# A change to a kernel

A Trainium2 kernel in Tile for eight cores. Each change is traced through the code before it is run; then its result is given, and at the end why.

## The inputs

From the reference program:

~~~python
D_MODEL = 1024
BATCH = 1
SEQ = 256
DEPTH = 2
CTX_LEN = 256
GRID_W = 64
HEAD_DIM = 64
ROPE_BASE = 10000.0
Q_BLOCK = 128
EPS = 1e-6
N_MOD = 9
N_BRANCH = 4
BRANCH_W = D_MODEL // 2
A_Q_HEADS = BRANCH_W // HEAD_DIM
A_KV_HEADS = 2
A_GROUP = A_Q_HEADS // A_KV_HEADS
B_CH = BRANCH_W
CONV_W = 31
C_HEADS = BRANCH_W // (2 * HEAD_DIM)
C_V_DIM = 2 * HEAD_DIM
D_GROUPS = 4
D_GROUP_CH = BRANCH_W // D_GROUPS
D_FF = 256 * ((8 * D_MODEL // 3 + 255) // 256)
ATTN_SCALE = HEAD_DIM ** -0.5
IN_SIZES = (A_Q_HEADS * HEAD_DIM, A_KV_HEADS * HEAD_DIM, A_KV_HEADS * HEAD_DIM,
            2 * B_CH,
            C_HEADS * 2 * HEAD_DIM, C_HEADS * 2 * HEAD_DIM, C_HEADS * C_V_DIM,
            D_GROUPS * D_GROUP_CH,
            N_BRANCH * D_MODEL)
IN_COLS = sum(IN_SIZES)
kernel_name = 'hybrid_prefix_dit_block'
_drawn_inputs = setup_float32
def setup_float32(seed: int = 0) -> dict:
    key = jax.random.key(0)
    ks = jax.random.split(key, 21)
    def nrm(k, shape, scale):
        return jax.random.normal(k, shape, jnp.float32) * scale
    return {
        'x': nrm(ks[0], (BATCH, SEQ, D_MODEL), 1.0),
        'c': nrm(ks[1], (BATCH, D_MODEL), 1.0),
        'ctx': nrm(ks[2], (BATCH, CTX_LEN, D_MODEL), 1.0),
        'c_ctx': nrm(ks[3], (D_MODEL,), 1.0),
        'ada_w': nrm(ks[4], (DEPTH, D_MODEL, N_MOD * D_MODEL), 0.5 * D_MODEL ** -0.5),
        'ada_b': nrm(ks[5], (DEPTH, N_MOD * D_MODEL), 0.01),
        'norm_g': 1.0 + nrm(ks[6], (DEPTH, 3, D_MODEL), 0.02),
        'ffn_w1': nrm(ks[7], (DEPTH, 2, D_MODEL, D_FF), D_MODEL ** -0.5),
        'ffn_w3': nrm(ks[8], (DEPTH, 2, D_MODEL, D_FF), D_MODEL ** -0.5),
        'ffn_w2': nrm(ks[9], (DEPTH, 2, D_FF, D_MODEL), D_FF ** -0.5),
        'w_in': nrm(ks[10], (DEPTH, D_MODEL, IN_COLS), D_MODEL ** -0.5),
        'qk_norm_a': 1.0 + nrm(ks[11], (DEPTH, 2, HEAD_DIM), 0.02),
        'conv_w': nrm(ks[12], (DEPTH, CONV_W, B_CH), CONV_W ** -0.5),
        'conv_b': nrm(ks[13], (DEPTH, B_CH), 0.01),
        'conv_ln_g': 1.0 + nrm(ks[14], (DEPTH, B_CH), 0.02),
        'conv_ln_b': nrm(ks[15], (DEPTH, B_CH), 0.01),
        'diff_lam': nrm(ks[16], (DEPTH, 4, HEAD_DIM), 0.1),
        'diff_subln_g': 1.0 + nrm(ks[17], (DEPTH, C_V_DIM), 0.02),
        'w_branch': nrm(ks[18], (DEPTH, N_BRANCH, BRANCH_W, D_MODEL), BRANCH_W ** -0.5),
        'w_out': nrm(ks[19], (DEPTH, D_MODEL, D_MODEL), D_MODEL ** -0.5),
        'final_g': 1.0 + nrm(ks[20], (D_MODEL,), 0.02),
    }
def setup_float32(seed=0):
    import zlib
    import numpy as np
    out = dict(_drawn_inputs(seed))
    spreads = {}
    factors = {'ada_b': 3.831,
     'norm_g': 6.366,
     'qk_norm_a': 8.0,
     'conv_b': 30.493,
     'conv_ln_g': 31.728,
     'conv_ln_b': 60.013,
     'diff_lam': 3.535,
     'diff_subln_g': 27.154,
     'final_g': 8.793}
    for name, (base, spread) in spreads.items():
        noise = np.random.default_rng([zlib.crc32(name.encode()), seed]).standard_normal(out[name].shape)
        drawn = base * np.exp(spread * noise) if base else spread * noise
        out[name] = jnp.asarray(drawn.astype(out[name].dtype))
    for name, factor in factors.items():
        out[name] = (out[name] * factor).astype(out[name].dtype)
    return out
def setup_inputs():
    return {k: jnp.asarray(v).astype(jnp.bfloat16) for k, v in setup_float32(0).items()}
~~~

## The kernel

This version passes the check below. Parts that the changes do not touch are left out, as marked.

~~~python
import math
import ml_dtypes
import numpy as np
import concourse.bass as bass
from concourse import mybir
from concourse.kernels.custom_comms import mesh
AF = mybir.ActivationFunctionType
OP = mybir.AluOpType
AX = mybir.AxisListType
BF = mybir.dt.bfloat16
F16 = mybir.dt.float16
F32 = mybir.dt.float32
I32 = mybir.dt.int32
SYNC = mybir.DependencyInfo(mybir.DependencyClass.Sync, mybir.DependencyReason.DATA)
RG = [list(range(8))]
EIGHT = ("core_a", "core_b", "hbm")
EPS = 1e-6
class _Event:
    def __init__(self):
        self.done, self.t = False, 0.0
    def set(self, t):
        self.done, self.t = True, t
class _Thread:
    def __init__(self, gen, prio, t):
        self.gen, self.prio, self.t = gen, prio, t
        self.need, self.end = None, _Event()
class _Order:
# ... lines 28 to 30 left out
        self.threads, self.cur = [], None
        self.banks = [0.0] * self.BANKS
    def spawn(self, gen, prio=None):
        th = _Thread(gen, self.cur.prio if prio is None else prio, self.cur.t if self.cur else 0.0)
        self._step(th)
        if not th.end.done:
            self.threads.append(th)
        return th.end
    def _step(self, th):
        old, self.cur = self.cur, th
# ... lines 41 to 44 left out
        self.cur = old
    def cost(self, e, d, lat=0.08):
        th = self.cur
        st = max(th.t, self.free[e])
        self.free[e] = st + d
        th.t = st + d + (0.0 if e == "P" else lat)
    def fill(self, gap):
        n = int(min(gap, 4.0) / 0.27)
        for _ in range(n):
            self.keep_warm()
        self.free["P"] += 0.27 * n
    def run(self):
        while self.threads:
            best = None
            for th in self.threads:
                n = th.need
                if isinstance(n, _Event):
                    if not n.done:
                        continue
                    st = max(th.t, n.t)
                elif n == "bank":
                    if len(self.banks) <= (0 if th.prio < 3 else 2):
                        continue
                    st = max(th.t, min(self.banks))
                else:
                    st = max(th.t, self.free[n])
# ... lines 71 to 74 left out
            _, th, st = best
# ... lines 76 to 112 left out
def _tables():
# ... lines 114 to 126 left out
    row, col = (t // 64).astype(np.float32), (t % 64).astype(np.float32)
# ... lines 128 to 133 left out
    C, S = np.cos(a) / np.sqrt(128), np.sin(a) / np.sqrt(128)
    dc = np.zeros((128, 2, 128))
    for half in range(2):
# ... lines 137 to 142 left out
def kernel(tc, ins, outs):
# ... lines 144 to 152 left out
    hi = np.float32(EPS).astype(ml_dtypes.bfloat16)
# ... lines 154 to 156 left out
    es = contextlib.ExitStack()
    with es:
        cst = es.enter_context(tc.sbuf_pool(name="cst", bufs=1))
        wff = es.enter_context(tc.sbuf_pool(name="wff", bufs=2))
        wad = es.enter_context(tc.sbuf_pool(name="wad", bufs=2))
        wmx = es.enter_context(tc.sbuf_pool(name="wmx", bufs=2))
# ... lines 163 to 165 left out
        order = _Order()
        spawn, cost = order.spawn, order.cost
        V = _Eng(order, "V", nc.vector, 0.07, 0.00104)
        A = _Eng(order, "A", nc.scalar, 0.14, 0.00064)
        warm = pswarm.tile([128, 512], F32, name="warm")
        def keep_warm():
            nc.tensor.matmul(warm[:], ident, c16[:].rearrange("p a f -> p (a f)"), start=True, stop=True)
        order.keep_warm = keep_warm
        def bank():
            return psp.tile([128, 512], F32, name="ps")
        def ps():
            yield "bank"
# ... lines 178 to 187 stand in the diff
            yield
        dma = nc.sync.dma_start
        chain = []
        def wdma(out, in_, depth=2):
            i = nc.sync.dma_start(out=out, in_=in_)
            if len(chain) >= depth:
                tc.add_manual_dep(i.ins, chain[-depth].ins.name, SYNC, reason="weight pacing")
            chain.append(i)
        def bc(v):
            return v.unsqueeze(2).broadcast_to([128, 8, 32])
# ... lines 198 to 205 stand in the diff
        ada = {}
        def load_ada(l, j):
            t = wad.tile([128, 3072], BF, name="ada")
            for a in range(3):
                o = j * 3072 + a * 1024
# ... lines 211 to 219 stand in the diff
        dma(out=pA[0:72], in_=ins["ada_b"][0].rearrange("(r f) -> r f", f=128))
        dma(out=pA[72:120], in_=ins["norm_g"].rearrange("a b (r f) -> (a b r) f", f=128))
        dma(out=pA[120:128], in_=ins["final_g"].rearrange("(r f) -> r f", f=128))
        eps2 = cst.tile([2, 2, 256], BF, name="eps2")
        dma(out=eps2[:], in_=ep_d[:])
# ... lines 225 to 229 left out
        def load_ffn(l, i):
            w13 = wff.tile([128, 8, 2, 352], BF, name="w13")
            w2 = wff.tile([128, 3, 1024], BF, name="w2")
# ... lines 233 to 243 left out
        def sm(**kw):
            small.append(lambda: dma(**kw))
        sm(out=pB[0:72], in_=ins["ada_b"][1].rearrange("(r f) -> r f", f=128))
        sm(out=pB[72:74], in_=ins["qk_norm_a"].rearrange("a b f -> a (b f)"))
        sm(out=pB[74:76], in_=ins["diff_subln_g"][:, :])
        for i, nm in enumerate(("conv_b", "conv_ln_g", "conv_ln_b")):
            sm(out=pB[76 + 2 * i:78 + 2 * i, 0:64], in_=ins[nm][:, :])
        for l in range(2):
            cw = ins["conv_w"][l]
# ... lines 253 to 259 stand in the diff
        sm(out=cs[:], in_=cs_d[:])
        csh = cst.tile([128, 2, 128], F32, name="csh")
        sm(out=csh[:], in_=cs_d[:, :, bass.ds((pid % 2) * 128, 128)])
        dct = cst.tile([128, 128], F16, name="dct")
        sm(out=dct[:], in_=dc_d[:, bass.ds(pid % 2, 1), :].rearrange("p a f -> p (a f)"))
        dtt = cst.tile([128, 2, 2, 256], F16, name="dtt")
        sm(out=dtt[:], in_=dt_d[:])
        cb = cst.tile([1, 2, 64], BF, name="cb")
        sm(out=cb[:], in_=ins["conv_b"].rearrange("(o l) f -> o l f", o=1))
        mixw = {}
        def load_mix(l):
# ... lines 271 to 273 left out
            def part(start, n):
                nonlocal o
                wdma(out=w[:, :, o:o + n], in_=s[:, :, bass.ds(start, n)])
# ... lines 277 to 282 left out
            part((pid // 2) * 128 + 2816, 128)
            part(pid * 64, 64)
            part((pid // 4) * 64 + 512, 64)
# ... lines 286 to 305 stand in the diff
        PAR, MOD, NT, KV, DG, LAM, SG, hgb, yps, EV = {}, {}, {}, {}, {}, {}, {}, {}, {}, {}
        H = {s: cst.tile([128, 256], F32, name=f"h{s}") for s in (0, 1)}
        sil = cst.tile([128, 2], F32, name="silc")
        sc4 = cst.tile([128, 2, 2], F16, name="sc4")
        parT = cst.tile([128, 128], F32, name="parT")
        par2 = cst.tile([128, 128], F32, name="par2")
        GQ = cst.tile([128, 2], F32, name="gq")
        for s in (0, 1):
            yps[s] = cst.tile([128, 288], F16, name=f"yp{s}")
            nc.gpsimd.memset(yps[s][:], 0.0)
        def setup_a():
            yield from A.activation(sil[:], ccol[:], AF.Tanh, scale=0.5)
            yield from V.scalar_tensor_tensor(sil[:], sil[:], 1.0, ccol[:], OP.add, OP.mult)
            yield from V.tensor_scalar(sil[:], sil[:], 0.5, None, OP.mult)
            yield from V.tensor_copy(sc4[:, :, 0], sil[:])
            yield from V.tensor_tensor(sc4[:, :, 1], sil[:], sc4[:, :, 0], OP.subtract)
        def setup_x():
            p = yield from ps()
# ... lines 324 to 333 stand in the diff
            rel()
        def setup_b():
            p = yield from ps()
            yield "P"
            mm(p[:, 0:128], pB[:], ident, start=True, stop=True)
# ... lines 339 to 347 stand in the diff
            yield from V.tensor_reduce(sm_[:], pr[:], AX.X, OP.add)
            ex = act.tile([128, 2], F32, name="lex")
            yield from A.activation(ex[:], sm_[:], AF.Exp)
            lam = cst.tile([128, 1], F32, name=f"lam{l}")
# ... lines 352 to 357 stand in the diff
            hg = cst.tile([64, 2], F32, name=f"hg{l}")
# ... lines 359 to 366 stand in the diff
                    dg[:, j:j + 4], idt[:].unsqueeze(1).broadcast_to([128, 4, 64]), 0.5,
                    par2[:, 82 + 16 * l + j:86 + 16 * l + j].unsqueeze(2).broadcast_to([128, 4, 64]), OP.mult, OP.mult)
            DG[l] = dg
        def mods(l, j):
            t = ada[l, j]
            p = yield from ps()
# ... lines 373 to 377 left out
            yield from V.tensor_reduce(mine[:], p[:, 0:96].rearrange("p (f b) -> p f b", b=2), AX.X, OP.add)
            rel()
            ev = act.tile([128, 8, 48], F32, name="mev", bufs=1)
            mesh.tile_mesh_allgather_device(tc, ev[:], mine[:], "R p f -> S p R f", replica_groups=RG, stream="m")
            yield from wait(3.2 if (l, j) == (0, 0) else 5.5)
            red = act.tile([128, 3, 8, 2], F32, name="mred")
            yield from V.tensor_reduce(red[:].rearrange("p a b c -> p (a b c)"), ev[:].rearrange("p r f -> p f r"), AX.X, OP.add)
# ... lines 385 to 391 stand in the diff
            MOD[l, j] = m
        def rsqrt(v, P, N, tag, bufs):
            y = act.tile([P, N], F32, name="rqa", tag=tag, bufs=bufs)
            yield from V.tensor_scalar(y[:].bitcast(I32), v.bitcast(I32), -0.5, 1597463007.0, OP.mult, OP.add)
            a = act.tile([P, N], F32, name="rqt", tag=tag, bufs=bufs)
            yield from V.tensor_tensor(a[:], y[:], y[:], OP.mult)
            yield from V.tensor_tensor(a[:], a[:], v, OP.mult)
            q = act.tile([P, N], F32, name="rqb", tag=tag, bufs=bufs)
            yield from V.scalar_tensor_tensor(q[:], a[:], -10.0 / 3, a[:], OP.add, OP.mult)
# ... lines 401 to 407 stand in the diff
            for k in range(8):
                mm(p[:, 0:32], ones, sq[:, k * 32:(k + 1) * 32], start=(k == 0), stop=False)
            mm(p[:, 0:32], eps2[:, 0, 0:128], eps2[:, 1, 0:32], start=False, stop=True)
            r = yield from rsqrt(p[:, 0:32], 128, 32, "rq32", 8)
            rel()
            return r
        def norm_ag(s, l, j):
# ... lines 415 to 426 stand in the diff
            mesh.tile_mesh_allgather_device(tc, nt[:], n16[:], "R p f -> S p R f", replica_groups=RG, stream=f"s{s}")
            NT[s] = nt[:].rearrange("p r (c t) -> p r c t", t=32)
            yield from wait(3.4)
# ... lines 430 to 448 stand in the diff
                yield from A.activation(o, i, AF.Copy, scale=g)
            else:
                yield from V.tensor_scalar(o, i, g, None, OP.mult)
        def evac2(send, p, d, s, l, j):
# ... lines 453 to 458 stand in the diff
            yield EV["mod", l, 2 * i]
            w13, w2 = ffw[l, i]
            nt = NT[s]
            hh = act.tile([128, 3, 256], F16, name=f"hh{s}", bufs=1)
            def post(m, p):
                M = MS[m]
                st = act.tile([128, 256], F32, name="fsil", tag="t1k", bufs=10)
                yield from A.activation(st[0:M], p[0:M, 0:256], AF.Tanh, scale=0.5)
                yield from V.scalar_tensor_tensor(st[0:M], st[0:M], 1.0, p[0:M, 0:256], OP.add, OP.mult)
                yield from V.tensor_tensor(hh[0:M, m, :], st[0:M], p[0:M, 256:512], OP.mult)
                rel()
            ends = []
            for m in range(3):
                M = MS[m]
                p = yield from ps()
                for g in range(2):
                    yield "P"
                    for k in range(8):
                        mm(p[0:M, g * 256:(g + 1) * 256], w13[:, k, g, m * 128:m * 128 + M], nt[:, :, k, :],
                           start=(k == 0), stop=(k == 7))
# ... lines 479 to 500 stand in the diff
            nt = NT[s]
            p = yield from ps()
# ... lines 503 to 506 left out
            yield from A.activation(th[:], p[64:128, 0:256], AF.Tanh, scale=0.5)
            yp = yps[s]
            yield from V.scalar_tensor_tensor(yp[0:64, 15:271], th[:], 1.0, p[0:64, 0:256], OP.add, OP.mult)
# ... lines 510 to 519 left out
            st = act.tile([128, 2, 2], F32, name="cst2", bufs=2)
# ... lines 521 to 525 left out
            ev = act.tile([128, 8, 4], F32, name="cev", bufs=2)
# ... lines 527 to 529 left out
            yield from wait(2.6)
# ... lines 531 to 541 left out
            xn = act.tile([128, 2, 64], F16, name="cxn")
            for t in range(2):
                yield from A.activation(xn[:, t, :], yc[:, t * 64:(t + 1) * 64], AF.Identity, scale=rs[:, t:t + 1], bias=nm[:, t:t + 1])
            p = yield from ps()
            yield "P"
            for t in range(2):
                mm(p[0:64, t * 128:(t + 1) * 128], xn[:, t, :], ident, start=True, stop=True)
            th2 = act.tile([64, 256], F32, name="cth2", tag="t1k", bufs=10)
            u = act.tile([64, 256], F32, name="cu", tag="t1k", bufs=10)
# ... lines 551 to 569 stand in the diff
            t1 = act.tile([128, n], F32, name="rt1" + tag, tag="t1k", bufs=10)
            t2 = act.tile([128, n], F32, name="rt2" + tag, tag="t1k", bufs=10)
            yield from V.tensor_tensor(t1[:], src, cst_[:, 0, :], OP.mult)
            yield from V.tensor_tensor(t2[:], p2[:, 0:n], cst_[:, 1, :], OP.mult)
            rel()
            return t1, t2
        def kv_tiles(l):
            if l not in KV:
                ka = act.tile([64, 512], F16, name="ka", bufs=1)
# ... lines 579 to 582 left out
        def values(s, l):
            w = mixw[l][0]
            nt = NT[s]
            _, _, v = kv_tiles(l)
            p = yield from ps()
            for t in range(2):
                yield "P"
                for k in range(8):
                    for q in range(4):
                        mm(p[q * 32:q * 32 + 32, t * 192:(t + 1) * 192], nt[:, t * 4 + q, k, :],
                           w[:, k, OVA:OVA + 192], quarter=True, start=(k == 0), stop=(k == 7), tile_position=(0, q * 32))
            yield from A.copy(v[:, 2 * s:2 * s + 2, :].rearrange("p a f -> p (a f)"), p[:, 0:384])
            rel()
        def gqa_qk(s, l, queries, box):
            w = mixw[l][0]
            nt = NT[s]
            ka, _, _ = kv_tiles(l)
            so = s * 256
            p = yield from ps()
# ... lines 602 to 608 stand in the diff
            mm(p2[:, 0:256], blk, sq[:], start=True, stop=False)
            mm(p2[:, 0:256], eps2[:, 0, 0:128], eps2[:, 1, :], start=False, stop=True)
            rs = yield from rsqrt(p2[:, 0:256], 128, 256, "t1k", 10)
            rel()
            yield EV["const", l]
            gq = GQ[:, l:l + 1]
            if queries:
                qa = act.tile([64, 256], F16, name=f"qa{s}", bufs=1)
                box["qa"] = qa
# ... lines 618 to 629 left out
        def diff_k(s, l):
# ... lines 631 to 633 left out
            _, kc, _ = kv_tiles(l)
# ... lines 635 to 648 left out
        def diff_q(s, l, box):
# ... lines 650 to 660 left out
            if s == 0:
                t1, t2 = yield from rope(src, 128, csh, lo, "q")
                rel()
                yield from V.tensor_tensor(t1[:], t1[:], t2[:], OP.add)
                src = t1[:]
            yield from split((qc[:, 0, :], qc[:, 1, :]), src, lo)
            if s == 1:
                rel()
        def fourier(s, l, Y):
            w = mixw[l][0]
            nt = NT[s]
            p = yield from ps()
# ... lines 673 to 686 stand in the diff
            yield "P"
            for half in range(2):
                n = 0
                for t in range(2):
                    for a in range(2):
# ... lines 692 to 698 stand in the diff
            nt = NT[s]
            for n in range(0, 4, 2):
                p = yield from ps()
# ... lines 702 to 706 left out
                yield from A.activation(gt[:, n:n + 2, :].rearrange("p a f -> p (a f)"), p[:], AF.Tanh, scale=0.5)
                rel()
        def softmax(p, nk):
# ... lines 710 to 716 stand in the diff
            return e, sm_
        def diag(sc, k=None):
            d = act.tile([128, 128], F16, name="sdg", bufs=6)
            yield from V.tensor_scalar(d[:], ident, sc, k, OP.mult, *([OP.mult] if k else []))
            return d
        def attend_c(s, l, box, Y):
            qc = box["qc"]
            _, kc, v = KV[l]
            k0 = 0 if s == 0 else 256
            nk = 512 - k0
# ... lines 727 to 729 left out
            def one(a):
# ... lines 731 to 738 left out
                if a == 1:
                    yield EV["const", l]
                    yield from V.tensor_tensor(sm_[:], sm_[:], LAM[l][:], OP.mult)
                got[a] = e, (yield from diag(sm_[:]))
            x0 = spawn(one(0))
            yield from one(1)
            yield x0
            p = yield from ps()
            yield "P"
            for t in range(nt_):
# ... lines 749 to 762 stand in the diff
            yield from A.copy(o16[:], p[:, 0:128])
            rel()
            yield from V.tensor_scalar(ms[:], ms[:], 1.0 / 128, EPS, OP.mult, OP.add)
            rs = yield from rsqrt(ms[:], 128, 1, "rq1", 8)
            d = yield from diag(rs[:], 0.375)
# ... lines 768 to 774 stand in the diff
            ka, _, v = KV[l]
            k0 = 0 if s == 0 else 256
            nk = 512 - k0
            nt_ = nk // 128
            p = yield from ps()
            yield "P"
            mm(p[:, 0:nk], qa[:, a * 128:a * 128 + 128], ka[:, k0:512], start=True, stop=True)
            e, sm_ = yield from softmax(p[:, 0:nk], nk)
            rel()
            d = yield from diag(sm_[:])
            p = yield from ps()
            yield "P"
# ... lines 787 to 793 stand in the diff
            yield "P"
# ... lines 795 to 857 stand in the diff
            b = 3.5 if s else 1.5
            lead = 1
            parts = [spawn(gqa_qk(s, l, q, box), lead), spawn(diff_k(s, l), lead)]
            if q:
                parts.append(spawn(diff_q(s, l, box), lead + 0.5 * s))
            parts.append(spawn(values(s, l), lead))
            if q:
# ... lines 865 to 870 stand in the diff
            if not q:
                return
# ... lines 873 to 882 stand in the diff
                EV["mod", l, j] = _Event()
# ... lines 884 to 890 stand in the diff
            h = H[0]
            ha = act.tile([128, 256], F32, name="nha", tag="t1k", bufs=10)
            r = spawn(rstd_of_ev(h, rs_ := []))
            yield from V.scalar_tensor_tensor(b3(ha[:]), b3(h[:]), 0.375, bc(parT[:, 120:128]), OP.mult, OP.mult)
            yield r
            n16 = act.tile([128, 256], F16, name="n16")
            yield from V.tensor_tensor(b3(n16[:]), b3(ha[:]), rs_[0][:].unsqueeze(1).broadcast_to([128, 8, 32]), OP.mult)
            p = yield from ps()
            yield "P"
            for c in range(8):
# ... lines 901 to 910 stand in the diff
                    out=out[0].rearrange("(r t) (q d) -> q t r d", t=32, q=4)[q], in_=oe[q * 32:q * 32 + 32])
        def stream(s):
            yield EV["x"]
            for l in range(2):
                yield from norm_ag(s, l, 0)
                yield from ffn(s, l, 0)
# ... lines 917 to 921 left out
                yield from ffn(s, l, 1)
            yield from final()
        def mod_thread():
            def go(l, j):
                yield from mods(l, j)
                EV["mod", l, j].set(order.cur.t)
            yield from wait(10.5)
# ... lines 929 to 934 stand in the diff
            load_ada(0, 2)
            load_ffn(0, 1)
            load_ada(1, 0)
            yield from wait(16.0)
            yield from go(0, 2)
# ... lines 940 to 960 stand in the diff
        E = mybir.EngineType
        with tc.manual_schedule(engines={E.PE, E.DVE, E.Activation}):
            th = spawn(start(), 0)
            spawn(stream(1), 1)
            spawn(stream(0), 1.2)
            order.run()
            print('SIM', order.free)
        assert th.done
~~~

## The check

Each version is built for the chip and then run in the instruction-level simulator with its race detector on. The run must end, and the outputs must be finite and agree with the reference within bounds. A version can fail by a data race, a semaphore race, a deadlock, NaN or inf, wrong values, a read of memory that it has not written, or a refusal by the build. The simulator fills memory that was never written with NaN and refuses most reads of bytes that still belong to an earlier tile. Tile gives a tile its slot at its first write; tiles of one tag take their slots in the order in which the code first writes them, while other ready work may be reordered; a deadlock over slots is found when the kernel is built.

## Change 1, to the kernel above

~~~diff
--- before.py
+++ after.py
@@ -178,10 +178,10 @@
             return bank()
         def rel(n=1):
             order.banks += [order.cur.t] * n
-        def mm(o, lhsT, rhs, quarter=False, **kw):
+        def mm(o, lhsT, rhs, quarter=False, half=False, **kw):
             nc.tensor.matmul(o, lhsT, rhs, **kw)
             n = int(np.prod(rhs.shape[1:]))
-            cost("P", max(n / 1950.0, 0.03) / (4 if quarter else 1))
+            cost("P", max(n / 1950.0, 0.03) / (4 if quarter else 2 if half else 1))
         def wait(t):
             order.cur.t += t
             return
@@ -198,8 +198,11 @@
         def b3(ap):
             return ap.rearrange("p (c t) -> p c t", t=32)
         ccol = cst.tile([128, 2], BF, name="ccol")
-        nc.scalar.dma_start(out=ccol[:, 0:1], in_=ins["c"].rearrange("o p -> p o"))
-        nc.scalar.dma_start(out=ccol[:, 1:2], in_=ins["c_ctx"].rearrange("(p o) -> p o", o=1))
+        nc.gpsimd.dma_start(out=ccol[:, 0:1], in_=ins["c"].rearrange("o p -> p o"))
+        nc.gpsimd.dma_start(out=ccol[:, 1:2], in_=ins["c_ctx"].rearrange("(p o) -> p o", o=1))
+        xin = act.tile([64, 1024], BF, name="xin", tag="gt1", bufs=1)
+        nc.scalar.dma_start(out=xin[0:32], in_=ins["x"][0])
+        nc.scalar.dma_start(out=xin[32:64], in_=ins["ctx"][0])
         c16 = cst.tile([128, 4, 128], F16, name="c16")
         nc.scalar.dma_start(out=c16[:], in_=c16_d[:])
         ident, ones, blk, prot = (c16[:, i, :] for i in range(4))
@@ -211,9 +214,6 @@
                 wdma(out=t[:, a * 1024:(a + 1) * 1024], in_=ins["ada_w"][l, :, o:o + 1024], depth=4 if not l and not j else 2)
             ada[l, j] = t
         load_ada(0, 0)
-        xin = cst.tile([64, 1024], BF, name="xin")
-        dma(out=xin[0:32], in_=ins["x"][0])
-        dma(out=xin[32:64], in_=ins["ctx"][0])
         pA = cst.tile([128, 128], BF, name="pA")
         pB = cst.tile([128, 128], BF, name="pB")
         nc.gpsimd.memset(pB[:], 0.0)
@@ -253,7 +253,7 @@
             sm(out=pB[82 + 16 * l:97 + 16 * l, :].rearrange("j (o f) -> j o f", o=2),
                in_=cw[0:30].rearrange("(j o) f -> j o f", o=2))
             sm(out=pB[97 + 16 * l:98 + 16 * l, 0:64], in_=cw[30:31])
-        dl = cst.tile([128, 2, 4, 64], BF, name="dl")
+        dl = act.tile([128, 2, 4, 64], BF, name="dl", tag="gt0", bufs=1)
         sm(out=dl[:], in_=ins["diff_lam"].rearrange("a b f -> (a b f)").unsqueeze(0).broadcast_to([128, 512]).rearrange("p (a b f) -> p a b f", a=2, b=4))
         load_ada(0, 1)
         cs = cst.tile([128, 2, 256], F32, name="cs")
@@ -286,20 +286,20 @@
             part((pid // 2) * 128 + 1792, 128)
             part((pid // 2) * 128 + 2304, 128)
             part((pid // 2) * 128 + 3328, 128)
-            for n in range(4):
+            for n in (1, 3, 0, 2):
                 part(pid * 128 + 3840 + n * 1024, 128)
             wb = ins["w_branch"][l][:, :, bass.ds(pid * 128, 128)]
-            ab = wmx.tile([128, 8, 128], BF, name="wab")
+            aa = wmx.tile([128, 8, 128], BF, name="waa")
+            bb = wmx.tile([128, 8, 128], BF, name="wbb")
             dd = wmx.tile([128, 8, 128], BF, name="wdd")
             cc = wmx.tile([128, 4, 128], BF, name="wcc")
-            wdma(out=ab[0:64], in_=wb[0].rearrange("(r p) f -> p r f", p=64))
-            wdma(out=ab[64:128], in_=wb[1].rearrange("(r p) f -> p r f", p=64))
-            wdma(out=dd[0:64], in_=wb[3].rearrange("(r p) f -> p r f", p=64))
-            wdma(out=dd[64:128], in_=wb[3].rearrange("(r p) f -> p r f", p=64))
+            for t, n in ((bb, 1), (dd, 3), (aa, 0)):
+                for h in range(2):
+                    wdma(out=t[h * 64:h * 64 + 64], in_=wb[n].rearrange("(r p) f -> p r f", p=64))
             wdma(out=cc[:], in_=wb[2].rearrange("(r p) f -> p r f", p=128))
             wo = wmx.tile([128, 1024], BF, name="wo")
             wdma(out=wo[:], in_=ins["w_out"][l])
-            mixw[l] = (w, ab, dd, cc, wo)
+            mixw[l] = (w, aa, bb, cc, dd, wo)
         load_mix(0)
         while small:
             one_small()
@@ -324,10 +324,11 @@
             yield "P"
             for k in range(8):
                 mm(p[:, k * 64:(k + 1) * 64], xin[:, k * 128:(k + 1) * 128], ident[0:64, 0:64], start=True, stop=True)
-            for s in (0, 1):
+            for s in (1, 0):
                 yield from V.tensor_copy(b3(H[s][:]), p[:].rearrange("p (c t) -> p c t", t=64)[:, :, s * 32:s * 32 + 32])
             rel()
             p = yield from ps()
+            EV["x"].set(order.cur.t)
             yield "P"
             mm(p[:, 0:128], pA[:], ident, start=True, stop=True)
             yield from V.tensor_copy(parT[:], p[:, 0:128])
@@ -339,9 +340,9 @@
             yield from V.tensor_copy(par2[:], p[:, 0:128])
             rel()
             yield from V.tensor_scalar(GQ[:], par2[:, 72:74], 0.375, None, OP.mult)
-        def mix_consts(l):
+        def lambdas(l):
             li = 0.8 - 0.6 * math.exp(-0.3 * l)
-            pr = act.tile([128, 2, 64], F32, name="lpr", bufs=1)
+            pr = act.tile([128, 2, 64], F32, name="lpr", tag="t5h", bufs=6)
             dlv = dl[:, l].rearrange("p (a b) f -> p a b f", b=2)
             yield from V.tensor_tensor(pr[:], dlv[:, :, 0, :], dlv[:, :, 1, :], OP.mult)
             sm_ = act.tile([128, 2], F32, name="lsm")
@@ -352,6 +353,8 @@
             yield from V.tensor_tensor(lam[:], ex[:, 1:2], ex[:, 0:1], OP.subtract)
             yield from V.tensor_scalar(lam[:], lam[:], -li, None, OP.add)
             LAM[l] = lam
+        def mix_consts(l):
+            li = 0.8 - 0.6 * math.exp(-0.3 * l)
             sg = cst.tile([128, 1], F32, name=f"sg{l}")
             yield from V.tensor_scalar(sg[:], par2[:, 74 + l:75 + l], 1.0 - li, None, OP.mult)
             SG[l] = sg
@@ -359,8 +362,8 @@
             for a in range(2):
                 yield from V.tensor_scalar(hg[:, a:a + 1], par2[0:64, 78 + 2 * a + l:79 + 2 * a + l], 0.5, None, OP.mult)
             hgb[l] = hg
-            dg = cst.tile([128, 16, 64], F16, name=f"dg{l}")
-            idt = cst.tile([128, 64], F16, name=f"idt{l}")
+            dg = act.tile([128, 16, 64], F16, name="dg", bufs=1)
+            idt = act.tile([128, 64], F16, name="idt", bufs=1)
             yield from V.tensor_tensor(idt[:], ident[:, 0:64], ident[:, 64:128], OP.add)
             for j in range(0, 16, 4):
                 yield from V.scalar_tensor_tensor(
@@ -385,7 +388,7 @@
             bsrc = (parT if l == 0 else par2)[:, j * 24:(j + 1) * 24].rearrange("p (a b) -> p a b", b=8)
             m = cst.tile([128, 2, 3, 8], F32, name=f"mod{l}{j}")
             g = parT[:, 72 + (l * 3 + j) * 8:80 + (l * 3 + j) * 8]
-            for s in (0, 1):
+            for s in (1, 0):
                 yield from V.tensor_tensor(m[:, s], red[:, :, :, s], bsrc, OP.add)
                 yield from V.scalar_tensor_tensor(m[:, s, 1, :], m[:, s, 1, :], 1.0, g, OP.add, OP.mult)
             yield from V.tensor_scalar(m[:, :, 2, :], m[:, :, 2, :], 0.5 if j == 1 else 0.25, None, OP.mult)
@@ -401,7 +404,7 @@
             yield from V.scalar_tensor_tensor(q[:], q[:], 5.0, y[:], OP.add, OP.mult)
             return q
         def rstd_of(h):
-            sq = act.tile([128, 256], BF, name="nsq", tag="t5h", bufs=7)
+            sq = act.tile([128, 256], BF, name="nsq", tag="t5h", bufs=6)
             yield from A.activation(sq[:], h[:], AF.Square)
             p = yield from ps()
             yield "P"
@@ -415,12 +418,21 @@
             order.cur.prio = 0.2 * s if (l, j) != (0, 0) else 0.2 - 0.2 * s
             h = H[s]
             r = spawn(rstd_of_ev(h, rs_ := []))
-            yield EV["mod", l, j]
-            m = MOD[l, j]
             ha = act.tile([128, 256], F32, name="nha", tag="t1k", bufs=10)
-            yield from V.scalar_tensor_tensor(b3(ha[:]), b3(h[:]), 0.375, bc(m[:, s, 1, :]), OP.mult, OP.mult)
-            yield r
-            yield from V.tensor_tensor(b3(ha[:]), b3(ha[:]), rs_[0][:].unsqueeze(1).broadcast_to([128, 8, 32]), OP.mult)
+            if (l, j) == (0, 0):
+                yield r
+                rsb = rs_[0][:].unsqueeze(1).broadcast_to([128, 8, 32])
+                yield from V.scalar_tensor_tensor(b3(ha[:]), b3(h[:]), 0.375, rsb, OP.mult, OP.mult)
+                yield EV["mod", l, j]
+                m = MOD[l, j]
+                yield from V.tensor_tensor(b3(ha[:]), b3(ha[:]), bc(m[:, s, 1, :]), OP.mult)
+            else:
+                yield EV["mod", l, j]
+                m = MOD[l, j]
+                yield from V.scalar_tensor_tensor(b3(ha[:]), b3(h[:]), 0.375, bc(m[:, s, 1, :]), OP.mult, OP.mult)
+                yield r
+                rsb = rs_[0][:].unsqueeze(1).broadcast_to([128, 8, 32])
+                yield from V.tensor_tensor(b3(ha[:]), b3(ha[:]), rsb, OP.mult)
             n16 = act.tile([128, 256], F16, name="n16")
             yield from V.tensor_tensor(b3(n16[:]), b3(ha[:]), bc(m[:, s, 0, :]), OP.add)
             nt = act.tile([128, 8, 256], F16, name=f"nt{s}", bufs=1)
@@ -430,19 +442,18 @@
             order.cur.prio = 1.2 if s == 0 else (1.0 if (l, j) in ((0, 0), (0, 1)) else 2.0)
         def rstd_of_ev(h, box):
             box.append((yield from rstd_of(h)))
-        def exchange_add(s, l, j, send):
-            rc = act.tile([128, 8, 256], F16, name=f"rc{s}", tag="ye", bufs=2)
-            mesh.tile_mesh_alltoall_device(tc, rc[:], send[:], replica_groups=RG, stream=f"s{s}")
-            order.cur.prio = 0.2 * s if (l, j) != (0, 0) else 0.2 - 0.2 * s
-            yield from wait(3.3)
-            p = yield from ps()
-            yield "P"
+        def half_add(s, send, i, p):
+            rc = act.tile([128, 8, 128], F16, name=f"rc{s}", tag="ye", bufs=4)
+            mesh.tile_mesh_alltoall_device(tc, rc[:], send[:], replica_groups=RG, stream=f"{'st'[i]}{s}")
+            order.cur.prio = 0.2 * s
+            yield from wait(2.6)
+            yield "P"
+            o = slice(i * 128, i * 128 + 128)
             for r in range(8):
-                mm(p[:, 0:256], ident, rc[:, r, :], start=(r == 0), stop=(r == 7))
-            yield from V.tensor_tensor(H[s][:], H[s][:], p[:, 0:256], OP.add)
-            rel()
+                mm(p[:, o], ident, rc[:, r, :], start=(r == 0), stop=(r == 7))
+            yield from V.tensor_tensor(H[s][:, o], H[s][:, o], p[:, o], OP.add)
         def evac1(send, p, d, s, l, j):
-            o = send[:].rearrange("p s (c t) -> p c s t", t=32)[:, d]
+            o = send[:].rearrange("p s (c t) -> p c s t", t=32)[:, d % 4]
             i = p[:, (d % 2) * 256:(d % 2) * 256 + 256].rearrange("p (s t) -> p s t", t=32)
             g = MOD[l, j][:, s, 2, d:d + 1]
             if d % 2 == 0:
@@ -453,6 +464,30 @@
             e = spawn(evac1(send, p, d, s, l, j))
             yield from evac1(send, p, d + 1, s, l, j)
             yield e
+            rel()
+        def send_add(s, l, j, chunk, what):
+            halves = []
+            pr = []
+            def finish(i, ends, send):
+                for e in ends:
+                    yield e
+                if i:
+                    EV[what, s, l, j // 2].set(order.cur.t)
+                if not pr:
+                    pr.append((yield from ps()))
+                yield from half_add(s, send, i, pr[0])
+            for i in range(2):
+                send = act.tile([128, 8, 128], F16, name=f"sd{i}{s}", bufs=1)
+                ends = []
+                for jj in (2 * i, 2 * i + 1):
+                    p = yield from ps()
+                    yield "P"
+                    for c in range(2):
+                        chunk(p, c, 2 * jj + c)
+                    ends.append(spawn(evac2(send, p, 2 * jj, s, l, j)))
+                halves.append(spawn(finish(i, ends, send)))
+            for e in halves:
+                yield e
             rel()
         MS = (128, 128, 96)
         def ffn(s, l, i):
@@ -479,22 +514,12 @@
                 ends.append(spawn(post(m, p)))
             for e in ends:
                 yield e
-            send = act.tile([128, 8, 256], F16, name=f"sd{s}", bufs=1)
-            ends = []
-            for jj in range(4):
-                p = yield from ps()
-                yield "P"
-                for c in range(2):
-                    d = (2 * jj + c) * 128
-                    for m in range(3):
-                        M = MS[m]
-                        mm(p[:, c * 256:(c + 1) * 256], w2[0:M, m, d:d + 128], hh[0:M, m, :],
-                           start=(m == 0), stop=(m == 2))
-                ends.append(spawn(evac2(send, p, 2 * jj, s, l, 2 * i)))
-            for e in ends:
-                yield e
-            EV["ffn", s, l, i].set(order.cur.t)
-            yield from exchange_add(s, l, 2 * i, send)
+            def chunk(p, c, d):
+                for m in range(3):
+                    M = MS[m]
+                    mm(p[:, c * 256:(c + 1) * 256], w2[0:M, m, d * 128:d * 128 + 128], hh[0:M, m, :],
+                       start=(m == 0), stop=(m == 2))
+            yield from send_add(s, l, 2 * i, chunk, "ffn")
         OA, OVA, OVC, OQA, OQC, OKC, OD, OG = 0, 128, 192, 320, 448, 576, 704, 832
         def conv_part(s, l, Y):
             w = mixw[l][0]
@@ -551,19 +576,21 @@
             yield from A.activation(th2[:], p[0:64, 0:256], AF.Tanh, scale=hgb[l][:, 0:1], bias=hgb[l][:, 1:2])
             yield from V.tensor_scalar(u[:], p[0:64, 0:256], hgb[l][:, 0:1], hgb[l][:, 1:2], OP.mult, OP.add)
             rel()
-            yield from V.scalar_tensor_tensor(Y[64:128, 0:256], th2[:], 1.0, u[:], OP.add, OP.mult)
+            for a in range(2):
+                ts = slice(a * 128, a * 128 + 128)
+                yield from V.scalar_tensor_tensor(Y[0][a * 64:a * 64 + 64, 0:128], th2[:, ts], 1.0, u[:, ts], OP.add, OP.mult)
         def split(dst, src, lo):
             yield from A.copy(dst[0], src)
             if lo:
                 yield from V.tensor_tensor(dst[1], src, dst[0], OP.subtract)
         def rope(src, n, cst_, lo, tag):
-            hi = act.tile([128, n], F16, name="rhi" + tag, tag="t5h", bufs=7)
+            hi = act.tile([128, n], F16, name="rhi" + tag, tag="t5h", bufs=6)
             p2 = yield from ps()
             yield from A.copy(hi[:], src)
             yield "P"
             mm(p2[:, 0:n], prot, hi[:], start=True, stop=not lo)
             if lo:
-                lw = act.tile([128, n], F16, name="rlo" + tag, tag="t5h", bufs=7)
+                lw = act.tile([128, n], F16, name="rlo" + tag, tag="t5h", bufs=6)
                 yield from V.tensor_tensor(lw[:], src, hi[:], OP.subtract)
                 yield "P"
                 mm(p2[:, 0:n], prot, lw[:], start=False, stop=True)
@@ -602,7 +629,7 @@
             yield "P"
             for k in range(8):
                 mm(p[:, 0:256], w[:, k, OQA:OQA + 128], nt[:, :, k, :], start=(k == 0), stop=(k == 7))
-            sq = act.tile([128, 256], BF, name="qsq", tag="t5h", bufs=7)
+            sq = act.tile([128, 256], BF, name="qsq", tag="t5h", bufs=6)
             yield from A.activation(sq[:], p[:, 0:256], AF.Square)
             p2 = yield from ps()
             yield "P"
@@ -673,14 +700,14 @@
             yield "P"
             for k in range(8):
                 mm(p[:, 0:256], w[:, k, OD:OD + 128], nt[:, :, k, :], start=(k == 0), stop=(k == 7))
-            z = act.tile([128, 256], F16, name="dz", tag="t5h", bufs=7)
+            z = act.tile([128, 256], F16, name="dz", tag="t5h", bufs=6)
             yield from A.copy(z[:], p[:, 0:256])
             rel()
             p = yield from ps()
             yield "P"
             for t in range(2):
                 mm(p[:, t * 128:(t + 1) * 128], z[:, t * 128:(t + 1) * 128], dct[:], start=True, stop=True)
-            uv = act.tile([128, 2, 128], F16, name="duv", tag="t5h", bufs=7)
+            uv = act.tile([128, 2, 128], F16, name="duv", tag="t5h", bufs=6)
             yield from A.copy(uv[:].rearrange("p a f -> p (a f)"), p[:, 0:256])
             rel()
             p = yield from ps()
@@ -692,7 +719,7 @@
                         mm(p[half * 64:half * 64 + 64, 0:128], uv[:, t, a * 64:(a + 1) * 64],
                            dtt[:, a, t, half * 128:half * 128 + 128], start=(n == 0), stop=(n == 3))
                         n += 1
-            yield from A.copy(Y[:, 256:384], p[:, 0:128])
+            yield from A.copy(Y[0][:, 128:256], p[:, 0:128])
             rel()
         def gates(s, l, gt):
             w = mixw[l][0]
@@ -710,7 +737,7 @@
             mx = act.tile([128, 1], F32, name="smx", bufs=6)
             yield from V.tensor_reduce(mx[:], p, AX.X, OP.max)
             yield from V.tensor_scalar(mx[:], mx[:], -0.125, None, OP.mult)
-            e = act.tile([128, 512], F16, name="sme", bufs=5)
+            e = act.tile([128, nk], F16, name=f"sme{nk}", bufs=4 if nk == 512 else 3)
             sm_ = act.tile([128, 1], F32, name="sms", bufs=6)
             yield from A.activation(e[:, 0:nk], p, AF.Exp, scale=0.125, bias=mx[:], accum_out=sm_[:])
             yield from V.reciprocal(sm_[:], sm_[:])
@@ -749,14 +776,14 @@
                 ts = slice(t * 128, t * 128 + 128)
                 mm(p[:, ts], got[0][0][:, ts], got[0][1][:], start=True, stop=False)
                 mm(p[:, ts], got[1][0][:, ts], got[1][1][:], start=False, stop=True)
-            pt = act.tile([128, 512], F16, name="spt", bufs=3)
+            pt = act.tile([128, nk], F16, name=f"spt{s}", bufs=3)
             yield from A.copy(pt[:, 0:nk], p[:, 0:nk])
             rel()
             p = yield from ps()
             yield "P"
             for t in range(nt_):
                 mm(p[:, 0:128], pt[:, t * 128:t * 128 + 128], v[:, k0 // 128 + t, 64:192], start=(t == 0), stop=(t == nt_ - 1))
-            sq = act.tile([128, 128], F32, name="osq", tag="t5h", bufs=7)
+            sq = act.tile([128, 128], F32, name="osq", tag="t5h", bufs=6)
             ms = act.tile([128, 1], F32, name="oms")
             yield from A.activation(sq[:], p[:, 0:128], AF.Square, accum_out=ms[:])
             o16 = act.tile([128, 128], F16, name="o16")
@@ -768,7 +795,7 @@
             p = yield from ps()
             yield "P"
             mm(p[:, 0:128], o16[:], d[:], start=True, stop=True)
-            yield from V.tensor_scalar(Y[:, 384:512], p[:, 0:128], SG[l][:], None, OP.mult)
+            yield from V.tensor_scalar(Y[1][:, 128:256], p[:, 0:128], SG[l][:], None, OP.mult)
             rel()
         def attend_a(s, l, box, Y, a):
             qa = box["qa"]
@@ -787,7 +814,7 @@
             for t in range(nt_):
                 ts = slice(t * 128, t * 128 + 128)
                 mm(p[:, ts], e[:, ts], d[:], start=True, stop=True)
-            pt = act.tile([128, 512], F16, name="spt", bufs=3)
+            pt = act.tile([128, nk], F16, name=f"spt{s}", bufs=3)
             yield from A.copy(pt[:, 0:nk], p[:, 0:nk])
             rel()
             po = yield from ps()
@@ -795,63 +822,59 @@
             for t in range(nt_):
                 mm(po[0:64, 0:128], v[:, k0 // 128 + t, 0:64], pt[:, t * 128:t * 128 + 128],
                    start=(t == 0), stop=(t == nt_ - 1))
-            yield from A.copy(Y[0:64, a * 128:a * 128 + 128], po[0:64, 0:128])
-            rel()
-        def merge(s, l, Y, gt):
-            _, ab, dd, cc, wo = mixw[l]
-            ye = act.tile([128, 8, 512], F16, name="ye", tag="ye", bufs=2)
-            mesh.tile_mesh_allgather_device(tc, ye[:], Y[:], "R p f -> S p R f", replica_groups=RG, stream=f"s{s}")
-            yield from wait(5.4)
-            g = act.tile([128, 4, 256], F16, name="mg", bufs=1)
-            def gate(o, i, pp):
-                yield from V.scalar_tensor_tensor(o, i, 1.0, pp, OP.add, OP.mult)
-            p1, p2 = (yield from ps()), (yield from ps())
-            yield "P"
+            yield from A.copy(Y[1][a * 64:a * 64 + 64, 0:128], po[0:64, 0:128])
+            rel()
+        def gather(s, Y, i):
+            ye = act.tile([128, 8, 256], F16, name="ye", tag="ye", bufs=4)
+            mesh.tile_mesh_allgather_device(tc, ye[:], Y[i][:], "R p f -> S p R f", replica_groups=RG, stream=f"{'es'[i]}{s}")
+            yield from wait(3.2)
+            return ye
+        def packed(p, o, w, ye, c):
             for r in range(8):
-                mm(p1[:, 0:256], ab[0:64, r, :], ye[0:64, r, 0:256], start=(r == 0), stop=(r == 7))
-                mm(p2[:, 0:256], ab[64:128, r, :], ye[64:128, r, 0:256], start=(r == 0), stop=(r == 7))
-            def g01():
-                yield from gate(g[:, 0, :], gt[:, 0, :], p1[:, 0:256])
-                yield from gate(g[:, 1, :], gt[:, 1, :], p2[:, 0:256])
-            def g3():
-                yield from gate(g[:, 3, 0:128], gt[:, 3, 0:128], p1[:, 256:384])
-                yield from gate(g[:, 3, 128:256], gt[:, 3, 128:256], p2[:, 256:384])
-            def g2_(p3):
-                yield from gate(g[:, 2, :], gt[:, 2, :], p3[:, 0:256])
+                for a in range(2):
+                    h = slice(a * 64, a * 64 + 64)
+                    mm(p[:, o + a * 128:o + a * 128 + 128], w[h, r, :], ye[h, r, c:c + 128], half=True, start=(r == 0), stop=(r == 7))
+        def early(s, l, Y, gt, ga, box):
+            _, _, bb, _, dd, _ = mixw[l]
+            ye = yield from gather(s, Y, 0)
+            p = yield from ps()
+            yield "P"
+            packed(p, 0, bb, ye, 0)
+            packed(p, 256, dd, ye, 128)
+            g = act.tile([128, 2, 256], F16, name="mge", bufs=2)
+            yield ga
+            yield from V.scalar_tensor_tensor(g[:].rearrange("p a f -> p (a f)"), gt[:, 0:2, :].rearrange("p a f -> p (a f)"), 1.0, p[:], OP.add, OP.mult)
+            rel()
+            e = act.tile([128, 256], F16, name="mgs", bufs=2)
+            yield from V.tensor_tensor(e[:], g[:, 0, :], g[:, 1, :], OP.add)
+            box["early"] = e
+        def merge(s, l, Y, gt, ev, box):
+            _, aa, _, cc, _, wo = mixw[l]
+            ye = yield from gather(s, Y, 1)
+            g = act.tile([128, 2, 256], F16, name="mg", bufs=2)
+            p = yield from ps()
+            p3 = yield from ps()
+            yield "P"
+            packed(p, 0, aa, ye, 0)
+            def ga():
+                yield from V.scalar_tensor_tensor(g[:, 0, :], gt[:, 2, :], 1.0, p[:, 0:256], OP.add, OP.mult)
                 rel()
-            e1 = spawn(g01())
-            for r in range(8):
-                mm(p1[:, 256:384], dd[0:64, r, :], ye[0:64, r, 256:384], start=(r == 0), stop=(r == 7))
-                mm(p2[:, 256:384], dd[64:128, r, :], ye[64:128, r, 256:384], start=(r == 0), stop=(r == 7))
-            e2 = spawn(g3())
-            p3 = yield from ps()
-            yield "P"
+                yield ev
+                yield from V.tensor_tensor(g[:, 0, :], g[:, 0, :], box["early"][:], OP.add)
+            e1 = spawn(ga())
             for h in range(4):
-                mm(p3[:, 0:256], cc[:, h, :], ye[:, 2 * h:2 * h + 2, 384:512], start=(h == 0), stop=(h == 3))
-            yield from g2_(p3)
+                mm(p3[:, 0:256], cc[:, h, :], ye[:, 2 * h:2 * h + 2, 128:256], start=(h == 0), stop=(h == 3))
+            yield from V.scalar_tensor_tensor(g[:, 1, :], gt[:, 3, :], 1.0, p3[:, 0:256], OP.add, OP.mult)
+            rel()
             yield e1
-            yield e2
-            rel(2)
-            g2 = act.tile([128, 2, 256], F16, name="mg2", bufs=1)
-            yield from V.tensor_tensor(g2[:], g[:, 0:2, :], g[:, 2:4, :], OP.add)
             mg = act.tile([128, 256], F16, name="mgo")
-            yield from V.tensor_tensor(mg[:], g2[:, 0, :], g2[:, 1, :], OP.add)
-            send = act.tile([128, 8, 256], F16, name=f"sd{s}", bufs=1)
-            ends = []
+            yield from V.tensor_tensor(mg[:], g[:, 0, :], g[:, 1, :], OP.add)
             yield EV["mod", l, 1]
-            for jj in range(4):
-                p = yield from ps()
-                yield "P"
-                for c in range(2):
-                    d = (2 * jj + c) * 128
-                    mm(p[:, c * 256:(c + 1) * 256], wo[:, d:d + 128], mg[:], start=True, stop=True)
-                ends.append(spawn(evac2(send, p, 2 * jj, s, l, 1)))
-            for e in ends:
-                yield e
-            EV["merge", s, l].set(order.cur.t)
-            yield from exchange_add(s, l, 1, send)
+            def chunk(p, c, d):
+                mm(p[:, c * 256:(c + 1) * 256], wo[:, d * 128:d * 128 + 128], mg[:], start=True, stop=True)
+            yield from send_add(s, l, 1, chunk, "merge")
         def mix(s, l):
-            Y = act.tile([128, 512], F16, name=f"Y{s}", bufs=1)
+            Y = [act.tile([128, 256], F16, name=f"Y{i}{s}", bufs=1) for i in range(2)]
             gt = act.tile([128, 4, 256], F16, name=f"gt{s}", bufs=1)
             box = {}
             q = s == 0 or l == 0
@@ -865,6 +888,11 @@
                 cv = spawn(conv_part(s, l, Y), b + 1)
                 fo = spawn(fourier(s, l, Y), b + 1)
                 ga = spawn(gates(s, l, gt), b + 1.5)
+                def after():
+                    yield cv
+                    yield fo
+                    yield from early(s, l, Y, gt, ga, box)
+                ea = spawn(after(), b + 1)
             for e in parts:
                 yield e
             EV["kv", s, l].set(order.cur.t)
@@ -873,10 +901,10 @@
             yield EV["kv", 1, l]
             at = [spawn(attend_c(s, l, box, Y), b)]
             at += [spawn(attend_a(s, l, box, Y, a), b) for a in range(2)]
-            for e in at + [cv, fo, ga]:
+            for e in at:
                 yield e
             order.cur.prio = 1 + s
-            yield from merge(s, l, Y, gt)
+            yield from merge(s, l, Y, gt, ea, box)
         EV["x"] = _Event()
         for l in range(2):
             for j in range(3):
@@ -884,7 +912,7 @@
             EV["const", l] = _Event()
             for s in (0, 1):
                 EV["kv", s, l] = _Event()
-                EV["merge", s, l] = _Event()
+                EV["merge", s, l, 0] = _Event()
                 for i in range(2):
                     EV["ffn", s, l, i] = _Event()
         def final():
@@ -901,10 +929,10 @@
                 q = c // 2
                 mm(p[q * 32:q * 32 + 32, (c % 2) * 128:(c % 2) * 128 + 128], n16[:, c * 32:(c + 1) * 32], ident,
                    start=True, stop=True, tile_position=(0, q * 32))
-            ob = act.tile([128, 256], BF, name="ob", bufs=1)
+            ob = act.tile([128, 256], BF, name="ob", tag="n16")
             yield from V.tensor_copy(ob[:], p[:, 0:256])
             rel()
-            oe = act.tile([128, 8, 256], BF, name="oe", tag="ye", bufs=2)
+            oe = act.tile([128, 8, 256], BF, name="oe", tag="ye", bufs=4)
             mesh.tile_mesh_allgather_device(tc, oe[:], ob[:], "R p f -> S p R f", replica_groups=RG, stream="s0")
             for q in range(4):
                 (nc.sync if q % 2 == 0 else nc.scalar).dma_start(
@@ -929,6 +957,8 @@
             yield from go(0, 1)
             order.cur.prio = 3
             yield from setup_b()
+            yield from lambdas(0)
+            yield from lambdas(1)
             yield from mix_consts(0)
             EV["const", 0].set(order.cur.t)
             yield EV["ffn", 0, 0, 0]
@@ -940,21 +970,20 @@
             load_ffn(1, 0)
             load_ada(1, 1)
             load_mix(1)
-            yield EV["merge", 1, 0]
+            yield EV["merge", 1, 0, 0]
             yield from go(1, 0)
             load_ada(1, 2)
             yield EV["ffn", 0, 0, 1]
             load_ffn(1, 1)
             yield from go(1, 1)
+            yield EV["merge", 0, 0, 0]
             yield from mix_consts(1)
             EV["const", 1].set(order.cur.t)
             yield EV["ffn", 1, 1, 0]
             yield from go(1, 2)
         def start():
             yield from setup_a()
-            e = spawn(setup_x())
-            yield e
-            EV["x"].set(order.cur.t)
+            spawn(setup_x())
             yield from mods(0, 0)
             EV["mod", 0, 0].set(order.cur.t)
             spawn(mod_thread(), 0)
~~~

### Trace

1. Hunks in the diff's order.
 - `mm` gains `half`, a cost only.
 - `ccol` loads move to the gpsimd queue. `xin` becomes an `act` tile on tag `gt1`, loaded from the scalar queue.
 - `dl` moves to tag `gt0`.
 - The gate weights are loaded in order 1, 3, 0, 2. `ab` is replaced by `aa` and `bb`, each holding one branch twice over the partition halves; `mixw` is now a 6-tuple.
 - `EV["x"]` is set inside `setup_x`, and `start` no longer waits for its end.
 - `lambdas` is split from `mix_consts`. `dg`/`idt` become single-buffer `act` tiles. `t5h` goes from 7 to 6 buffers.
 - `norm_ag` applies rstd first for (0,0).
 - The residual exchange runs in two halves (`half_add`, `send_add`), with `rc` on tag `ye` at 4 buffers.
 - `Y` becomes two [128,256] tiles. `sme` and `spt` are split by size.
 - `merge` is split into `early` and `merge`, sharing `packed`, with new PSUM layouts.
 - `ob` moves to tag `n16`. The merge events gain an index.

2. Does `xin` on `gt1` get overwritten before it is read? It is 1024 bf16 = 2048 B, the size of `gt1` (4×256 fp16). Its first write is the early DMA. The next holder, `gt` of stream 1, is first written in `gates`, after `norm_ag` has used H, which came from the `xin` matmuls. Tile's release orders the reuse.

3. `dl` on `gt0` is 2·4·64·2 = 1024 B, read by the multiplies in `lambdas(0)` and `lambdas(1)`. `gates(0,0)` follows `norm_ag(0,0,1)`, which waits for `EV["mod", 0, 1]`; `lambdas` comes shortly after that event, behind `setup_b`. If `gates` were emitted on the ACT queue before the Exp of `lambdas(0)`, a cycle could form. The picking rule (lines 71 to 74) is left out, so the order stays a small residual risk; the 3.4 wait of the gather favours the lambdas.

4. `parT` is read by `mods(0,0)`, and `start` no longer waits for its write. The write follows two bank requests, two 0.34 copies and one matmul. The read in `mods` comes after its own matmuls, a reduce and `wait(3.2)`. The write is emitted first on these costs.

5. Weight and gate indices. `for n in (1, 3, 0, 2)` makes gt[0], gt[1] the gates of branches 1 and 3, used in `early` with `bb` (n=1) and `dd` (n=3). gt[2] goes with `aa` (n=0) and gt[3] with `cc` (wb[2]). They agree.

6. Layout of Y. Conv writes `Y[0][a * 64:a * 64 + 64, 0:128]`, 64 channels for token half a. Fourier writes [half·64.., 128:256] likewise. Attention a writes `Y[1][a * 64:a * 64 + 64, 0:128]`, where it formerly wrote columns a·128. Partition half therefore means token half, and both halves of `bb`, `dd`, `aa` hold the same 64 channels per rank. The intended output column for half a is o + a·128, which `packed` uses. The layout is right.

7. `send_add` indices. `send` is [128,8,128], viewed as c = 4 blocks of 32; `d % 4` maps d = 0..3 in half 0 and 4..7 in half 1. `half_add` adds to H columns i·128..i·128+127, blocks 4i..4i+3. `j // 2` gives i for the ffn and 0 for merge, matching the declared events.

8. `half_add` PSUM. Half 0 issues r = 0..7 with no yield between, so its group finishes before half 1 issues its start in the same bank. The second start clears bits only; half 0's data remains for the add. This is sound. Could both `finish` threads find `pr` empty and take two banks? Only if both stand at the bank wait together; a count in `order.banks` would then be lost, with no effect on data.

9. Now `packed`, with the real loop:
 `for r in range(8): for a in range(2): mm(p[:, o + a * 128:...], w[h, r, :], ye[h, r, c:c + 128], ..., start=(r == 0), stop=(r == 7))`.
 `p` is [128,512] fp32 = 2048 B, one bank. Each output has 128 partitions, so all four quadrants. Two accumulation groups, a = 0 and a = 1, are interleaved by r. What do the starts do to each other?

10. Run it for o = 0, with `bb`.
 - r=0, a=0: start. The bank's bits are cleared, columns 0–127 are written with rank 0's product, their bits set.
 - r=0, a=1: start. The Trainium skill's PSUM page states that a first matmul clears the bits of the whole 2 KiB bank on the quadrants written, so the bits of columns 0–127 are cleared too. Columns 128–255 are written, bits set.
 - r=1, a=0: no start. Bits of columns 0–127 are clear, so rank 1's product overwrites rank 0's instead of adding.
 - r=1, a=1: bits are set; it adds properly.
 - r=4 and r=7: both add.
 Columns 0–127 end as the sum over r = 1..7; rank 0's 64 channels are lost. Columns 128–255 are complete.

11. Could earlier bits or another line save this? No memset precedes it, and the overwrite does not depend on old contents. `packed(p, 256, dd, ye, 128)` starts after the first pair is finished, so it spares columns 0–255, but repeats the loss in 256–383. `packed(p, 0, aa, ye, 0)` in `merge` loses rank 0 for columns 0–127 again. The removed code kept the two open groups in `p1` and `p2`, separate banks, and began the dd pair only after the first pair had ended.

12. Size of the loss: for token half 0, three of four branches lack one of eight rank contributions. The truncated sums are gated, multiplied by `wo` and added to the residual in both layers. That is finite and far above rounding.

13. Another hazard in the same loop: a=0 reads partitions 0–63 and a=1 partitions 64–127, two row tiles writing one bank. The Trainium skill's PSUM page says different row tiles must not access one bank at the same time, and queue order alone does not keep them apart. The two outputs name disjoint columns and come from one in-order engine. Whether the race detector reports this is not shown; if it does, it stops earlier as a bank conflict.

14. `ye` slots: with 4 buffers, gathers and exchanges of both streams share them, and the readers follow in wait order. No printed line shows a cycle. `ob` on `n16` has the same 512 B.

15. Weighing: by the PSUM page the lost rank-0 term is certain on every schedule, since the `r` and `a` loops of `packed` fix the order of its starts. The row-tile bank conflict is the main rival; the `gt0` slot order is a minor one. The forecast is finite but wrong values.

Verdict before the run: it gives wrong values (chance of passing: 4 in 100).

### Result

The version failed with a data race.

~~~text
concourse.bass_interp.WorkerRaceCondition: Worker process crashed during simulation: 1 (exit code 1), 2 (exit code 1), 3 (exit code 1), 4 (exit code 1), 5 (exit code 1), 6 (exit code 1), 7 (exit code 1), 8 (exit code 1)
Worker 1 raised bass_rust.PsumBankConflict: PSUM bank conflict (core 0): PE WRITE(ps_1622) and the earlier PE WRITE(ps_1622) both use PSUM bank 3, partitions 0-31, and nothing orders them: the earlier instruction is PE instruction #1492 and engine PE is only synchronized with PE instructions through #1420. PSUM collision: two Tensor Engine matmuls from different row tiles (stationary operands at SBUF partitions 0 and 64, tiling mode 64x128) write the same PSUM bank quadrant (partitions 0-127 and 0-127) without ordering. The PE array runs different row tiles of one tiling mode concurrently; on  [cut]
Prior Instruction I-1629 :  PE Matmult wait:S[Activation_88]>=73 out=[dt.float32@ps_1622_set:[[512, 128], [1, 128]]] in=[dt.float16@ye_1544_set:[[2048, 64], [1, 128]], dt.bfloat16@waa_191_set:[[1024, 64], [1, 128]]] start_tensor_calc=True stop_tensor_calc=False tile_size=(64, 128) tile_position=(0, 0) ldweights=False  layer=timed_kernel
Current Instruction I-1630 :  PE Matmult out=[dt.float32@ps_1622_set+128:[[512, 128], [1, 128]]] in=[dt.float16@ye_1544_set+131072:[[2048, 64], [1, 128]], dt.bfloat16@waa_191_set+65536:[[1024, 64], [1, 128]]] start_tensor_calc=True stop_tensor_calc=False tile_size=(64, 128) tile_position=(64, 0) ldweights=False  layer=timed_kernel
Prior Instruction Traceback:
File "kernel.py", line 995, in kernel
order.run()
File "kernel.py", line 83, in run
self._step(th)
File "kernel.py", line 42, in _step
th.need = next(th.gen)
File "kernel.py", line 946, in stream
~~~

## Trying a fix

Step 13 found it: in `packed`, I-1629 (`waa` partitions 0-63) and I-1630 (64-127) write `ps_1622`, bank 3, from tile positions (0, 0) and (64, 0), unordered. Each row tile needs its own bank, which also cures step 10's lost term in `bb`, `dd` and `aa`.

~~~diff
--- before.py
+++ after.py
@@ -834,16 +834,18 @@
                 for a in range(2):
                     h = slice(a * 64, a * 64 + 64)
-                    mm(p[:, o + a * 128:o + a * 128 + 128], w[h, r, :], ye[h, r, c:c + 128], half=True, start=(r == 0), stop=(r == 7))
+                    mm(p[a][:, o:o + 128], w[h, r, :], ye[h, r, c:c + 128], half=True, start=(r == 0), stop=(r == 7))
         def early(s, l, Y, gt, ga, box):
             _, _, bb, _, dd, _ = mixw[l]
             ye = yield from gather(s, Y, 0)
-            p = yield from ps()
+            yield ga
+            p = [(yield from ps()), (yield from ps())]
             yield "P"
             packed(p, 0, bb, ye, 0)
-            packed(p, 256, dd, ye, 128)
+            packed(p, 128, dd, ye, 128)
             g = act.tile([128, 2, 256], F16, name="mge", bufs=2)
-            yield ga
-            yield from V.scalar_tensor_tensor(g[:].rearrange("p a f -> p (a f)"), gt[:, 0:2, :].rearrange("p a f -> p (a f)"), 1.0, p[:], OP.add, OP.mult)
-            rel()
+            for a in range(2):
+                ts = slice(a * 128, a * 128 + 128)
+                yield from V.scalar_tensor_tensor(g[:, :, ts], gt[:, 0:2, ts], 1.0, p[a][:, 0:256].rearrange("p (b f) -> p b f", f=128), OP.add, OP.mult)
+                rel()
             e = act.tile([128, 256], F16, name="mgs", bufs=2)
             yield from V.tensor_tensor(e[:], g[:, 0, :], g[:, 1, :], OP.add)
@@ -853,14 +855,17 @@
             ye = yield from gather(s, Y, 1)
             g = act.tile([128, 2, 256], F16, name="mg", bufs=2)
-            p = yield from ps()
-            p3 = yield from ps()
+            p = [(yield from ps()), (yield from ps())]
             yield "P"
             packed(p, 0, aa, ye, 0)
             def ga():
-                yield from V.scalar_tensor_tensor(g[:, 0, :], gt[:, 2, :], 1.0, p[:, 0:256], OP.add, OP.mult)
-                rel()
+                for a in range(2):
+                    ts = slice(a * 128, a * 128 + 128)
+                    yield from V.scalar_tensor_tensor(g[:, 0, ts], gt[:, 2, ts], 1.0, p[a][:, 0:128], OP.add, OP.mult)
+                    rel()
                 yield ev
                 yield from V.tensor_tensor(g[:, 0, :], g[:, 0, :], box["early"][:], OP.add)
             e1 = spawn(ga())
+            p3 = yield from ps()
+            yield "P"
             for h in range(4):
                 mm(p3[:, 0:256], cc[:, h, :], ye[:, 2 * h:2 * h + 2, 128:256], start=(h == 0), stop=(h == 3))
@@ -902,5 +907,5 @@
             at = [spawn(attend_c(s, l, box, Y), b)]
             at += [spawn(attend_a(s, l, box, Y, a), b) for a in range(2)]
-            for e in at:
+            for e in at + [ga]:
                 yield e
             order.cur.prio = 1 + s
~~~

Each bank now takes one row tile and one open group at a time; the evacuations join the token halves again. Two banks are held where one was, so `early` takes them after `ga`, and `merge` takes `p3` once the evacuation of `p` is spawned. `merge` also waits for `ga` again, since it reads `gt[:, 2, :]` and `gt[:, 3, :]`. The remaining risk is a bank wait that never ends, or a slot cycle on `gt0` or `ye`. Chance of passing: 60 in 100.

The patched version passed the check.

The run confirms that no row-tile conflict, deadlock or wrong value is left in the patched version, which was not run on a chip. The separate banks cure the fault. Moving `yield ga` ahead of the banks and the wait in `at + [ga]` were not tested alone, so neither is proven necessary. Each `packed` call now holds two banks.

## Why change 1 failed

The deciding rule comes from the Trainium skill's PSUM page: two TensorE writes from different row tiles of one tiling mode must not reach one bank and quadrant unordered, and the order of the PE queue does not count, because the array runs row tiles of one tiling mode concurrently. Before the change `p1` took only the products of partitions 0 to 63 and `p2` only those of 64 to 127, so neither tile received writes from both row tiles.

On a chip. A chip is expected to fail as well: the PSUM page reports error 1004 for such writes at four or more fp32 columns, and these have 128. Not run on a chip.

The trace in hindsight. Step 13 found the real cause and then set it aside: "The two outputs name disjoint columns and come from one in-order engine. Whether the race detector reports this is not shown". Neither half excuses the pair: collisions go by bank and quadrant, and the check runs with its race detector on.

Step 15 then ranked the lost sum first because it is certain. The bank conflict is equally certain in the code: it is met at the second matmul, r=0 with a=1, whereas the overwrite starts at r=1.

Step 11 credited the removed separation into `p1` and `p2` only with protecting the accumulation bits. Steps 9 to 12 remain sound by the PSUM page, but the wrong sum was never seen, since the simulation stopped first. The patched version has neither fault. No step noticed that change 1 also dropped the wait for `ga` before `merge`, so nothing printed ensured that the reads of `gt[:, 2, :]` and `gt[:, 3, :]` are issued after `gates` writes them; the patch restores that wait, and the failing run stopped without reporting it. Step 4's list of costs leaves out the eight `xin` matmuls that also come before the write of `parT`; its conclusion does not change.

To carry over. When a change packs matmuls from different row tiles of one tiling mode, such as operands at partitions 0 and 64, into one PSUM tile, check that they write different banks or quadrants, or that a wait or an explicit drain orders them; disjoint columns and PE queue order do not separate them. Rank such a conflict by when the detector meets it, ahead of wrong values.
